# A change to a kernel

A Trainium2 kernel in Tile for eight cores. Each change is traced through the code before it is run; then its result is given, and at the end why.

## The reference

~~~python
import math
import jax, jax.numpy as jnp
from jax import lax
import numpy as np
D_MODEL = 1024
BATCH = 1
SEQ = 512
DEPTH = 1
HEAD_DIM = 64
N_HEADS_MOBA = 8
N_HEADS_SB = 8
WIDTH_MOBA = N_HEADS_MOBA * HEAD_DIM
WIDTH_SB = N_HEADS_SB * HEAD_DIM
MOBA_BLOCK = 256
MOBA_TOPK = 3
MOBA_Q_CHUNK = 16
SB_Q_BLOCK = 128
REL_BUCKETS = 32
REL_MAX_DIST = 128
NORM_EPS = 1e-6
NEG_INF = -1e30
PROJ_SPLITS = [WIDTH_MOBA] * 4 + [WIDTH_SB] * 4 + [D_MODEL] * 2
IN_WIDTH = sum(PROJ_SPLITS)
SPLIT_POINTS = [int(c) for c in np.cumsum(PROJ_SPLITS)[:-1]]
kernel_name = "hybrid_moba_stickbreaking_block"
def rms_norm(x, w):
    xf = x.astype(jnp.float32)
    y = xf * lax.rsqrt(jnp.mean(xf * xf, axis=-1, keepdims=True) + NORM_EPS)
    return (y * w.astype(jnp.float32)).astype(x.dtype)
def split_heads(t, n_heads):
    b, s, _ = t.shape
    return t.reshape(b, s, n_heads, HEAD_DIM).transpose(0, 2, 1, 3)
def merge_heads(t):
    b, h, s, dh = t.shape
    return t.transpose(0, 2, 1, 3).reshape(b, s, h * dh)
def t5_bucket(dist):
    n = jnp.maximum(dist, 0)
    max_exact = REL_BUCKETS // 2
    nf = jnp.maximum(n, 1).astype(jnp.float32)
    large = max_exact + (jnp.log(nf / max_exact) / math.log(REL_MAX_DIST / max_exact)
                         * (REL_BUCKETS - max_exact)).astype(jnp.int32)
    large = jnp.minimum(large, REL_BUCKETS - 1)
    return jnp.where(n < max_exact, n, large)
def moba_attention(q, k, v, rel_bias):
    b, h, s, dh = q.shape
    nb = -(-s // MOBA_BLOCK)
    s_pad = nb * MOBA_BLOCK
    top = min(MOBA_TOPK, nb)
    scale = dh ** -0.5
    pad = ((0, 0), (0, 0), (0, s_pad - s), (0, 0))
    q, k, v = jnp.pad(q, pad), jnp.pad(k, pad), jnp.pad(v, pad)
    k_blk = k.reshape(b, h, nb, MOBA_BLOCK, dh)
    v_blk = v.reshape(b, h, nb, MOBA_BLOCK, dh)
    k_mean = jnp.mean(k_blk.astype(jnp.float32), axis=3)
    n_chunks = s_pad // MOBA_Q_CHUNK
    q_chunks = q.reshape(b, h, n_chunks, MOBA_Q_CHUNK, dh).transpose(2, 0, 1, 3, 4)
    bi = jnp.arange(b)[:, None, None, None]
    hi = jnp.arange(h)[None, :, None, None]
    offs = jnp.arange(MOBA_BLOCK)
    blk_ids = jnp.arange(nb)
    def one_chunk(args):
        qc, ci = args
        t = ci * MOBA_Q_CHUNK + jnp.arange(MOBA_Q_CHUNK)
        cur = (ci * MOBA_Q_CHUNK) // MOBA_BLOCK
        gate = jnp.einsum('bhqd,bhnd->bhqn', qc.astype(jnp.float32), k_mean)
        gate = jnp.where(blk_ids < cur, gate, NEG_INF)
        _, idx = lax.top_k(gate, top)
        valid = idx < cur
        k_sel = k_blk[bi, hi, idx]
        v_sel = v_blk[bi, hi, idx]
        pos_sel = idx[..., None] * MOBA_BLOCK + offs
        bias_sel = rel_bias[hi[..., None], t5_bucket(t[:, None, None] - pos_sel)]
        logit_sel = jnp.einsum('bhqd,bhqjkd->bhqjk', qc, k_sel).astype(jnp.float32) * scale + bias_sel
        logit_sel = jnp.where(valid[..., None], logit_sel, NEG_INF).reshape(b, h, MOBA_Q_CHUNK, top * MOBA_BLOCK)
        k_own = lax.dynamic_index_in_dim(k_blk, cur, axis=2, keepdims=False)
        v_own = lax.dynamic_index_in_dim(v_blk, cur, axis=2, keepdims=False)
        dist_own = t[:, None] - (cur * MOBA_BLOCK + offs)[None, :]
        bias_own = rel_bias[:, t5_bucket(dist_own)]
        logit_own = jnp.einsum('bhqd,bhkd->bhqk', qc, k_own).astype(jnp.float32) * scale + bias_own
        logit_own = jnp.where(dist_own >= 0, logit_own, NEG_INF)
        p = jax.nn.softmax(jnp.concatenate([logit_sel, logit_own], axis=-1), axis=-1).astype(v.dtype)
        p_sel = p[..., :top * MOBA_BLOCK].reshape(b, h, MOBA_Q_CHUNK, top, MOBA_BLOCK)
        p_own = p[..., top * MOBA_BLOCK:]
        return (jnp.einsum('bhqjk,bhqjkd->bhqd', p_sel, v_sel)
                + jnp.einsum('bhqk,bhkd->bhqd', p_own, v_own))
    out = lax.map(one_chunk, (q_chunks, jnp.arange(n_chunks)))
    out = out.transpose(1, 2, 0, 3, 4).reshape(b, h, s_pad, dh)
    return out[:, :, :s]
def stick_breaking_attention(q, k, v):
    s_len = q.shape[2]
    scale = q.shape[-1] ** -0.5
    outs = []
    for i in range(s_len // SB_Q_BLOCK):
        t0, t1 = i * SB_Q_BLOCK, (i + 1) * SB_Q_BLOCK
        z = jnp.einsum('bhqd,bhkd->bhqk', q[:, :, t0:t1], k[:, :, :t1]).astype(jnp.float32) * scale
        past = jnp.arange(t1)[None, :] < (t0 + jnp.arange(SB_Q_BLOCK))[:, None]
        log_1m = jnp.where(past, jax.nn.log_sigmoid(-z), 0.0)
        shifted = jnp.concatenate([log_1m[..., 1:], jnp.zeros_like(log_1m[..., :1])], axis=-1)
        suffix = lax.cumsum(shifted, axis=3, reverse=True)
        w = jnp.where(past, jnp.exp(jax.nn.log_sigmoid(z) + suffix), 0.0).astype(v.dtype)
        outs.append(jnp.einsum('bhqk,bhkd->bhqd', w, v[:, :, :t1]))
    return jnp.concatenate(outs, axis=2)
def setup_float32(seed: int = 0) -> dict:
    key = jax.random.key(0)
    ks = jax.random.split(key, 10)
    f32 = jnp.float32
    x = jax.random.normal(ks[0], (BATCH, SEQ, D_MODEL), f32)
    norm_w = 1.0 + 0.02 * jax.random.normal(ks[1], (DEPTH, D_MODEL), f32)
    w_in = jax.random.normal(ks[2], (DEPTH, D_MODEL, IN_WIDTH), f32) * D_MODEL ** -0.5
    merge_gate_b = 0.01 * jax.random.normal(ks[3], (DEPTH, 2 * D_MODEL), f32)
    q_norm_w = 1.0 + 0.02 * jax.random.normal(ks[4], (DEPTH, HEAD_DIM), f32)
    k_norm_w = 1.0 + 0.02 * jax.random.normal(ks[5], (DEPTH, HEAD_DIM), f32)
    rel_bias = 0.2 * jax.random.normal(ks[6], (N_HEADS_MOBA, REL_BUCKETS), f32)
    w_up_moba = jax.random.normal(ks[7], (DEPTH, WIDTH_MOBA, D_MODEL), f32) * WIDTH_MOBA ** -0.5
    w_up_sb = jax.random.normal(ks[8], (DEPTH, WIDTH_SB, D_MODEL), f32) * WIDTH_SB ** -0.5
    w_out = jax.random.normal(ks[9], (DEPTH, D_MODEL, D_MODEL), f32) * D_MODEL ** -0.5
    return {"x": x, "norm_w": norm_w, "w_in": w_in, "merge_gate_b": merge_gate_b,
            "q_norm_w": q_norm_w, "k_norm_w": k_norm_w, "rel_bias": rel_bias,
            "w_up_moba": w_up_moba, "w_up_sb": w_up_sb, "w_out": w_out}
def reference_float32(x, norm_w, w_in, merge_gate_b, q_norm_w, k_norm_w, rel_bias, w_up_moba, w_up_sb, w_out):
    for l in range(DEPTH):
        h = rms_norm(x, norm_w[l])
        proj = h @ w_in[l]
        qa, ka, va, za, qb, kb, vb, zb, gl_a, gl_b = jnp.split(proj, SPLIT_POINTS, axis=-1)
        qa = rms_norm(split_heads(qa, N_HEADS_MOBA), q_norm_w[l])
        ka = rms_norm(split_heads(ka, N_HEADS_MOBA), k_norm_w[l])
        oa = moba_attention(qa, ka, split_heads(va, N_HEADS_MOBA), rel_bias)
        ob = stick_breaking_attention(split_heads(qb, N_HEADS_SB), split_heads(kb, N_HEADS_SB),
                                      split_heads(vb, N_HEADS_SB))
        ya = (merge_heads(oa) * jax.nn.silu(za)) @ w_up_moba[l]
        yb = (merge_heads(ob) * jax.nn.silu(zb)) @ w_up_sb[l]
        gb = merge_gate_b[l]
        y = jax.nn.sigmoid(gl_a + gb[:D_MODEL]) * ya + jax.nn.sigmoid(gl_b + gb[D_MODEL:]) * yb
        x = x + y @ w_out[l]
    return x
_drawn_inputs = setup_float32
def setup_float32(seed=0):
    import zlib
    import numpy as np
    out = dict(_drawn_inputs(seed))
    spreads = {}
    factors = {'norm_w': 7.659,
     'merge_gate_b': 42.633,
     'q_norm_w': 8.0,
     'k_norm_w': 8.0,
     'rel_bias': 6.823}
    for name, (base, spread) in spreads.items():
        noise = np.random.default_rng([zlib.crc32(name.encode()), seed]).standard_normal(out[name].shape)
        drawn = base * np.exp(spread * noise) if base else spread * noise
        out[name] = __import__('jax').numpy.asarray(drawn.astype(out[name].dtype))
    for name, factor in factors.items():
        out[name] = (out[name] * factor).astype(out[name].dtype)
    return out
def setup_inputs():
    return {k: jnp.asarray(v).astype(jnp.bfloat16) for k, v in setup_float32(0).items()}
def reference(**inputs):
    out = reference_float32(**{k: v.astype(jnp.float32) for k, v in inputs.items()})
    return jax.tree.map(lambda v: v.astype(jnp.bfloat16), out)
~~~

## The kernel

This version passes the check below.

~~~python
import math
import ml_dtypes
import numpy as np
import concourse.bass as bass
from concourse import mybir
from concourse.libnrt import PhysicalAddress, get_dma_mask_from_physical, logical_to_physical_core_id
BF = mybir.dt.bfloat16
F32 = mybir.dt.float32
F32R = mybir.dt.float32r
A = mybir.AluOpType
AF = mybir.ActivationFunctionType
AX = mybir.AxisListType
NEG = -1e30
EPS = 1e-6
GROUPS = [list(range(8))]
NW = 384
def input_shard_spec():
    return {"rel_bias": (("core_a", "core_b", "hbm"), None)}
def _bucket(n):
    if n < 16:
        return max(n, 0)
    v = 16 + int(np.float32(np.log(np.float32(n) / np.float32(16.0))) / np.float32(math.log(8.0)) * np.float32(16))
    return min(v, 31)
def _onehot():
    oh = np.zeros((33, NW), np.float32)
    for m in range(NW):
        dist = 255 - m
        oh[32 if dist < 0 else _bucket(dist), m] = 1.0
    oh[31] -= 1.0
    return oh.astype(ml_dtypes.bfloat16)
def kernel(tc, ins, outs):
    nc = tc.nc
    V, S, G, T = nc.vector, nc.scalar, nc.gpsimd, nc.tensor
    nc.scalar.preload_act_table_set("natural_log_exp_and_others")
    oh_dram = nc.inline_tensor(_onehot(), name="onehot_buckets")
    with (
        tc.sbuf_pool(name="sb", bufs=1) as sb,
        tc.psum_pool(name="ps", bufs=8) as pp,
        tc.tile_pool(name="dr", bufs=1, space=bass.MemoryType.DRAM) as dr,
    ):
        def ps(name, dt=F32, n=512):
            return pp.tile([128, n], dt, name=name, tag="b")
        def st(shape, dt, name):
            return sb.tile(shape, dt, name=name)
        x0 = ins["x"][0]
        nw8 = st([8, 128], BF, "nw8")
        rbc = st([32, 1], BF, "rbc")
        qkn = st([128, 1], BF, "qkn")
        rb = st([33, 1], BF, "rb")
        xT = st([128, 8, 512], BF, "xT")
        wqk, wv, wz = (st([128, 8, 2, 64], BF, n) for n in ("wqk", "wv", "wz"))
        wqkb = st([128, 8, 128], BF, "wqkb")
        wg = st([128, 8, 256], BF, "wg")
        oh = st([33, NW], BF, "oh")
        gsm = st([128, 2], BF, "gsm")
        row = st([1, NW], F32R, "row")
        xmy = st([128, 4, 128], BF, "xmy")
        wup = st([128, 8, 1024], BF, "wup")
        wout = [st([128, 8, 256], BF, f"wout{c}") for c in range(4)]
        hT = st([128, 256], F32R, "hT")
        win = ins["w_in"][0].rearrange("(t p) (s c) -> p t s c", p=128, c=512)
        wing = ins["w_in"][0].rearrange("(t p) (s c) -> p t s c", p=128, c=1024)
        ident = st([128, 128], BF, "ident")
        warm = st([128, 512], BF, "warm")
        ones = st([128, 128], BF, "ones")
        blkr = st([128, 128], F32R, "blkr")
        epsr = st([128, 128], F32R, "epsr")
        flip = st([128, 128], F32R, "flip")
        smask = st([128, 256], BF, "smask")
        nincl = st([128, 128], F32R, "nincl")
        nones = st([128, 128], F32R, "nones")
        qm, km, qs, ks = (st([128, 512], F32R, n) for n in ("qm", "km", "qs", "ks"))
        vv = st([128, 4, 128], BF, "vv")
        xr = st([128, 8, 512], F32R, "xr")
        xsq = st([128, 8, 512], BF, "xsq")
        wqkr = st([128, 8, 128], F32R, "wqkr")
        xb = st([128, 8, 512], BF, "xb")
        xh = st([128, 8, 512], BF, "xh")
        nwf = st([128, 8], F32, "nwf")
        og = [st([128, 8, 256], BF, f"og{c}") for c in range(2)]
        qknf = st([128, 1], F32, "qknf")
        nwb = st([128, 8], BF, "nwb")
        R = st([128, 512], F32, "R")
        mcol = st([128, 4], F32R, "mcol")
        identr = st([128, 128], F32R, "identr")
        rcol = st([128, 4], F32, "rcol")
        sq = st([128, 512], F32R, "sq")
        rq = st([128, 512], F32, "rq")
        HS = [slice(0, 256), slice(256, 512)]
        QT = [slice(i * 128, (i + 1) * 128) for i in range(4)]
        def scale_w(eng, dst, src, k0, k1):
            n = dst.shape[2]
            eng.tensor_tensor(dst[:, k0:k1, :], src[:, k0:k1].rearrange("p t g c -> p t (g c)"),
                              nwb[:, k0:k1].unsqueeze(2).broadcast_to([128, k1 - k0, n]), op=A.mult)
        E = mybir.EngineType
        with tc.manual_schedule(engines={E.SP, E.PE, E.DVE, E.Activation, E.Pool}):
            nc.sync.dma_start_transpose(out=xT[:, 0:4, :], in_=x0[:, 0:512])
            nc.sync.dma_start_transpose(out=xT[:, 4:8, :], in_=x0[:, 512:1024])
            pid = nc.sync.partition_id()
            rbd = ins["rel_bias"][:, :]
            def load_w(eng, p, w, s0, s1):
                for g, s in enumerate((s0, s1)):
                    eng.dma_start(out=w[:, :, g] if len(w.shape) == 4 else w[:, :, g * 64:(g + 1) * 64],
                                  in_=win[:, :, s, bass.ds(p * 64, 64)])
            gpid = nc.gpsimd.partition_id()
            apid = nc.scalar.partition_id()
            def load_g(eng, p, w, g, s, ks):
                eng.dma_start(out=w[:, ks, g], in_=win[:, ks, s, bass.ds(p * 64, 64)])
            load_g(G, gpid, wqk, 0, 0, slice(0, 4))
            load_g(S, apid, wqk, 1, 1, slice(0, 4))
            S.dma_start(out=nw8[:], in_=ins["norm_w"][0].rearrange("(t p) -> t p", p=128))
            S.dma_start(out=rbc[0:32, :], in_=rbd.rearrange("o r -> r o"))
            load_g(G, gpid, wqk, 0, 0, slice(4, 8))
            load_g(S, apid, wqk, 1, 1, slice(4, 8))
            V.memset(warm[:], 0.0)
            S.dma_start(out=oh[:], in_=oh_dram[:, :])
            load_w(nc.sync, pid, wv, 2, 6)
            load_w(nc.sync, pid, wz, 3, 7)
            G.memset(ident[:], 0.0)
            G.affine_select(out=ident[:], in_=ident[:], compare_op=A.not_equal, fill=1.0, base=0,
                            pattern=[[-1, 128]], channel_multiplier=1)
            load_w(G, gpid, wqkb, 4, 5)
            V.memset(rb[:], NEG)
            V.memset(ones[:], 1.0)
            V.memset(blkr[:].bitcast(F32), 0.0)
            V.memset(blkr[0:64, 0:64].bitcast(F32), 1.0 / 64)
            V.memset(blkr[64:128, 64:128].bitcast(F32), 1.0 / 64)
            V.memset(nones[:].bitcast(F32), -1.0)
            V.memset(smask[:], 0.0)
            V.tensor_copy(identr[:], ident[:])
            V.tensor_scalar(epsr[:], ident[:], EPS, None, op0=A.mult)
            def mk_xb(k):
                V.tensor_scalar(xb[:, k, :], xT[:, k, :], nwf[:, k:k + 1], None, op0=A.mult)
            p_w = ps("p_w")
            def warmup(n, p_w=p_w):
                for _ in range(n):
                    T.matmul(p_w[:], lhsT=warm[:, 0:128], rhs=warm[:], start=True, stop=True)
            warmup(9)
            p_s = pp.tile([128, 8], BF, name="p_s", tag="b")
            T.transpose(p_s[:], nw8[:], ident[0:8, 0:8])
            V.tensor_copy(xr[:, 0, :], xT[:, 0, :])
            V.tensor_copy(nwb[:], p_s[:])
            V.tensor_copy(nwf[:], p_s[:])
            V.tensor_scalar(rb[0:32, :], rbc[0:32, :], 8.0, None, op0=A.mult)
            V.tensor_copy(xr[:, 1, :], xT[:, 1, :])
            G.tensor_copy(xr[:, 2, :], xT[:, 2, :])
            warmup(2)
            def bias_row2():
                rd = row[:].bitcast(F32)
                nc.sync.dma_start(out=qkn[0:64, :], in_=ins["q_norm_w"].rearrange("o r -> r o"))
                nc.sync.dma_start(out=qkn[64:128, :], in_=ins["k_norm_w"].rearrange("o r -> r o"))
                nc.sync.dma_start(out=hT[:].bitcast(F32), in_=bass.AP(rd.tensor, rd.offset, [list(rd.ap[0]), [1, 128], [1, 256]]))
            wov = ins["w_out"][0].rearrange("(t p) d -> p t d", p=128)
            def load_out(c, t0=0, t1=8):
                nc.sync.dma_start(out=wout[c][:, t0:t1, :], in_=wov[:, t0:t1, c * 256:(c + 1) * 256])
            def late_loads():
                bias_row2()
                for g in range(2):
                    nc.sync.dma_start(out=wg[:, :, g * 128:(g + 1) * 128],
                                      in_=wing[:, :, 4 + g, bass.ds(pid * 128, 128)])
                for h in range(2):
                    nc.sync.dma_start(out=xmy[h * 64:(h + 1) * 64],
                                      in_=x0[bass.ds(pid * 64, 64), :].rearrange("p (c h f) -> p c h f", h=2, f=128)[:, :, h])
                nc.sync.dma_start(out=wup[0:64], in_=ins["w_up_moba"][0].rearrange("(h p) d -> p h d", p=64))
                nc.sync.dma_start(out=wup[64:128], in_=ins["w_up_sb"][0].rearrange("(h p) d -> p h d", p=64))
                load_out(0)
                load_out(1)
            p_qk, p_sc = ps("p_qk"), ps("p_sc")
            def mm(p, w, rhs, k, lo=0):
                T.matmul(p[:], lhsT=w[:, k, lo:lo + 128], rhs=rhs[:, k, :], start=(k == 0), stop=(k == 7))
            def mm_sc(k):
                if k == 0:
                    T.matmul(p_sc[:, 0:4], lhsT=warm[:, 0:128], rhs=warm[:, 0:4], start=True, stop=False)
                for t in range(4):
                    T.matmul(p_sc[:, t:t + 1], lhsT=xsq[:, k, QT[t]], rhs=ones[:, 0:1], start=False, stop=False)
                if k == 6:
                    T.matmul(p_sc[:, 0:4], lhsT=warm[:, 0:128], rhs=warm[:, 0:4], start=False, stop=True)
            for k in range(7):
                S.activation(xsq[:, k, :], xT[:, k, :], AF.Square)
            mm_sc(0)
            mm_sc(1)
            for k in range(0, 4, 2):
                scale_w(V, wqkr, wqk, k, k + 2)
            V.tensor_copy(xr[:, 3, :], xT[:, 3, :])
            V.tensor_copy(xr[:, 4, :], xT[:, 4, :])
            for g in range(2):
                V.tensor_tensor(wqkr[:, 4:8, g * 64:(g + 1) * 64], wqk[:, 4:8, g],
                                nwb[:, 4:8].unsqueeze(2).broadcast_to([128, 4, 64]), op=A.mult)
            V.tensor_tensor(xsq[:, 7, :], xT[:, 7, :], xT[:, 7, :], op=A.mult)
            for k in range(5, 8):
                G.tensor_copy(xr[:, k, :], xT[:, k, :])
            G.memset(flip[:].bitcast(F32), 0.0)
            G.affine_select(out=flip[:].bitcast(F32), in_=flip[:].bitcast(F32), compare_op=A.not_equal, fill=1.0, base=-127,
                            pattern=[[1, 128]], channel_multiplier=1)
            for c in range(2):
                m = smask[:, c * 128:(c + 1) * 128]
                G.affine_select(out=m, in_=m, compare_op=A.is_gt, fill=NEG, base=0,
                                pattern=[[1, 128]], channel_multiplier=-1)
            G.memset(nincl[:].bitcast(F32), -1.0)
            G.affine_select(out=nincl[:].bitcast(F32), in_=nincl[:].bitcast(F32), compare_op=A.is_ge, fill=0.0,
                            base=0, pattern=[[-1, 128]], channel_multiplier=1)
            mm(p_qk, wqkr, xr, 0)
            mm(p_qk, wqkr, xr, 1)
            mm_sc(2)
            mm(p_qk, wqkr, xr, 2)
            mm(p_qk, wqkr, xr, 3)
            mm_sc(3)
            mm_sc(4)
            p_r0 = ps("p_r0")
            T.matmul(p_r0[0:1, 0:NW], lhsT=rb[:], rhs=oh[:], start=True, stop=True)
            S.copy(row[:], p_r0[0:1, 0:NW])
            mm_sc(5)
            mm(p_qk, wqkr, xr, 4)
            mm(p_qk, wqkr, xr, 5)
            mm_sc(7)
            mm_sc(6)
            mm(p_qk, wqkr, xr, 6)
            mm(p_qk, wqkr, xr, 7)
            for k in range(3):
                mk_xb(k)
            V.tensor_scalar(mcol[:], p_sc[:, 0:4], 1.0 / 1024, EPS, op0=A.mult, op1=A.add)
            for h in range(2):
                S.activation(sq[:, HS[h]], p_qk[:, HS[h]], AF.Square)
            late_loads()
            for k in range(3, 8):
                mk_xb(k)
            V.tensor_copy(qknf[:], qkn[:])
            p_qkb = ps("p_qkb")
            mrow = [mcol[:, t:t + 1].broadcast_to([128, 128]) for t in range(4)]
            p_mse = ps("p_mse")
            p_ms = [ps("p_ms0"), ps("p_ms1")]
            for t in range(4):
                T.matmul(p_mse[:, QT[t]], lhsT=mrow[t], rhs=identr[:], start=True, stop=True)
            mm(p_qkb, wqkb, xb, 0)
            for h in range(2):
                T.matmul(p_ms[h][:, 0:256], lhsT=blkr[:], rhs=sq[:, HS[h]], start=True, stop=False)
                for t in range(2):
                    T.matmul(p_ms[h][:, QT[t]], lhsT=mrow[2 * h + t], rhs=epsr[:], start=False, stop=(t == 1))
            for k in range(1, 8):
                mm(p_qkb, wqkb, xb, k)
            S.activation(R[:], p_mse[:], AF.Ln)
            S.activation(rcol[:], mcol[:].bitcast(F32), AF.Ln)
            for h in range(2):
                S.activation(rq[:, HS[h]], p_ms[h][:, 0:256], AF.Ln)
            for h in range(2):
                S.activation(rq[:, HS[h]], rq[:, HS[h]], AF.Exp, scale=-0.5)
            S.activation(R[:], R[:], AF.Exp, scale=-0.5)
            S.activation(rcol[:], rcol[:], AF.Exp, scale=-0.5)
            S.preload_act_table_set("softplus")
            for h in range(2):
                V.scalar_tensor_tensor(qm[0:64, HS[h]], in0=p_qk[0:64, HS[h]], scalar=qknf[0:64, :],
                                       in1=rq[0:64, HS[h]], op0=A.mult, op1=A.mult)
                V.scalar_tensor_tensor(km[0:64, HS[h]], in0=p_qk[64:128, HS[h]], scalar=qknf[64:128, :],
                                       in1=rq[64:128, HS[h]], op0=A.mult, op1=A.mult)
            V.scalar_tensor_tensor(qs[64:128, :], in0=p_qkb[0:64, :], scalar=0.125, in1=R[0:64, :],
                                   op0=A.mult, op1=A.mult)
            V.tensor_tensor(ks[64:128, :], p_qkb[64:128, :], R[64:128, :], op=A.mult)
            mgb = ins["merge_gate_b"].rearrange("o (g d) -> (o g) d", g=2)
            G.dma_start(out=gsm[:], in_=mgb[:, bass.ds(gpid * 128, 128)].rearrange("g p -> p g"))
            for k in range(8):
                G.tensor_tensor(xh[:, k, :], xb[:, k, :], R[:], op=A.mult)
            for c in range(2):
                G.memset(og[c][:], 0.0)
            p_v = ps("p_v")
            def mm_v(t):
                for k in range(8):
                    T.matmul(p_v[:, QT[t]], lhsT=xb[:, k, QT[t]], rhs=wv[:, k].rearrange("p g c -> p (g c)"),
                             start=(k == 0), stop=(k == 7))
            p_z = ps("p_z")
            def mm_z(k0, k1):
                for k in range(k0, k1):
                    T.matmul(p_z[:], lhsT=wz[:, k].rearrange("p g c -> p (g c)"), rhs=xb[:, k, :],
                             start=(k == 0), stop=(k == 7))
            mm_z(0, 6)
            zB, sA, zC, zA, sB, sC = (ps(n) for n in ("zB", "sA", "zC", "zA", "sB", "sC"))
            sreg = [sA[:, 0:128], sA[:, 128:384], sB[:, 0:384], sC[:, 0:512]]
            def zmm(out, t, c0, start):
                T.matmul(out, lhsT=ks[64:128, QT[t]], rhs=qs[64:128, c0:512], start=start, stop=False)
            def smm(i, start):
                T.matmul(sreg[i], lhsT=qm[0:64, QT[i]], rhs=km[0:64, 0:128 * (i + 1)], start=start, stop=False)
            def near(i, stop=True):
                n, w = 128 * (i + 1), 128 * min(i + 1, 2)
                T.matmul(sreg[i][:, n - w:n], lhsT=flip[:], rhs=hT[:, 256 - w:256], start=False, stop=stop)
            zmm(zB[:, 128:512], 1, 128, True)
            smm(1, True)
            smm(0, False)
            zmm(zB[:, 0:128], 3, 384, False)
            T.matmul(zB[:, 0:256], lhsT=ident[:], rhs=smask[:, 0:256], start=False, stop=True)
            near(1, False)
            near(0)
            zmm(zC[:, 0:256], 2, 256, True)
            smm(2, True)
            T.matmul(zC[:, 0:128], lhsT=ident[:], rhs=smask[:, 0:128], start=False, stop=True)
            zmm(zA[:], 0, 0, True)
            smm(3, True)
            T.matmul(zA[:, 0:128], lhsT=ident[:], rhs=smask[:, 0:128], start=False, stop=True)
            near(2)
            near(3)
            zreg = {"B": (zB[:, 0:512], slice(0, 512)), "C": (zC[:, 0:256], slice(512, 768)),
                    "A": (zA[:, 0:512], slice(768, 1280))}
            spos = {3: slice(0, 128), 1: slice(128, 512), 2: slice(512, 768), 0: slice(768, 1280)}
            sp = st([128, 1280], F32R, "sp")
            wT = st([128, 1280], BF, "wT")
            def suffix(b, later):
                for out, j in later:
                    T.matmul(out, lhsT=nones[:], rhs=sp[:, spos[j]], start=False, stop=False, skip_group_check=True)
                T.matmul(zreg[b][0], lhsT=nincl[:], rhs=sp[:, zreg[b][1]], start=False, stop=True,
                         skip_group_check=True)
            def weights(b):
                S.activation(wT[:, zreg[b][1]], zreg[b][0], AF.Exp)
            for b in "BCA":
                S.activation(sp[:, zreg[b][1]], zreg[b][0], AF.Softplus)
            S.preload_act_table_set("exp_and_others")
            zs = st([128, 512], F32, "zs")
            sg = st([128, 512], F32, "sg")
            sz = st([128, 512], F32, "sz")
            mx = st([128, 4], F32, "mx")
            den = st([128, 4], F32, "den")
            P = [st([128, 128 * (i + 1)], BF, f"P{i}") for i in range(4)]
            pT = st([128, 10, 128], BF, "pT")
            def rowmax(i):
                V.reduce_max(mx[:, i:i + 1], sreg[i], axis=AX.X)
                V.tensor_scalar(mx[:, i:i + 1], mx[:, i:i + 1], -0.125, None, op0=A.mult)
            mm_z(6, 8)
            for i in range(4):
                rowmax(i)
            V.tensor_tensor(zs[:], p_z[:], R[:], op=A.mult)
            suffix("C", [(zC[:, 128:256], 3)])
            suffix("B", [(zB[:, 384:512], 3), (zB[:, 256:512], 2)])
            suffix("A", [(zA[:, 384:512], 3), (zA[:, 256:512], 2), (zA[:, 128:512], 1)])
            for i in range(4):
                S.activation(P[i][:], sreg[i], AF.Exp, scale=0.125, bias=mx[:, i:i + 1], accum_out=den[:, i:i + 1])
            for b in "CBA":
                weights(b)
            for i in range(4):
                V.reciprocal(den[:, i:i + 1], den[:, i:i + 1])
                V.tensor_scalar(P[i][:], P[i][:], den[:, i:i + 1], None, op0=A.mult)
            off = (0, 1, 3, 6)
            PT = [pp.tile([128, 8, 128], BF, name=f"PT{c}", tag="b") for c in range(2)]
            def tr(i):
                for j in range(i + 1):
                    T.transpose(PT[i // 2][:, off[i] + j - (3 if i >= 2 else 0), :], P[i][:, QT[j]], ident[:])
            def evac(c):
                b0, n = ((0, 3), (3, 7))[c]
                V.tensor_copy(pT[:, b0:b0 + n, :], PT[c][:, 0:n, :])
            p_g = [ps("p_g0"), ps("p_g1")]
            gsrc = st([128, 2, 8, 64], BF, "gsrc")
            gbf = st([128, 2], F32, "gbf")
            def gate_logits(g, k0, k1):
                for k in range(k0, k1):
                    mm(p_g[g], wg, xh, k, g * 128)
            def gate_tanh(g):
                S.activation(gsrc[:, g].rearrange("p s f -> p (s f)"), p_g[g][:], AF.Tanh, scale=0.5,
                             bias=gbf[:, g:g + 1])
            V.tensor_scalar(gbf[:], gsm[:], 0.5, None, op0=A.mult)
            mm_v(0)
            mm_v(1)
            mm_v(2)
            tr(0)
            tr(1)
            evac(0)
            mm_v(3)
            tr(2)
            tr(3)
            V.tensor_tensor(vv[:], p_v[:].rearrange("p (t c) -> p t c", t=4),
                            rcol[:].unsqueeze(2).broadcast_to([128, 4, 128]), op=A.mult)
            evac(1)
            gate_logits(0, 0, 5)
            S.activation(sg[:], zs[:], AF.Tanh, scale=0.5)
            p_oab = ps("p_oab")
            ob = p_oab[64:128, :]
            T.matmul(ob[:, 128:512], lhsT=vv[:, 1, 64:128], rhs=wT[:, spos[1]], start=True, stop=False)
            T.matmul(ob[:, 256:512], lhsT=vv[:, 2, 64:128], rhs=wT[:, spos[2]], start=False, stop=False)
            T.matmul(ob[:, 384:512], lhsT=vv[:, 3, 64:128], rhs=wT[:, spos[3]], start=False, stop=False)
            T.matmul(ob[:, 128:512], lhsT=vv[:, 0, 64:128], rhs=wT[:, 896:1280], start=False, stop=True)
            T.matmul(ob[:, 0:128], lhsT=vv[:, 0, 64:128], rhs=wT[:, 768:896], start=True, stop=True)
            def pv(i):
                for j in range(i + 1):
                    T.matmul(p_oab[0:64, QT[i]], lhsT=vv[:, j, 0:64], rhs=pT[:, off[i] + j, :], start=(j == 0), stop=(j == i))
            for i in range(4):
                pv(i)
            V.scalar_tensor_tensor(sz[:], in0=sg[:], scalar=1.0, in1=zs[:], op0=A.add, op1=A.mult)
            osrc = st([128, 8, 64], BF, "osrc")
            V.scalar_tensor_tensor(osrc[:].rearrange("p s f -> p (s f)"), in0=p_oab[:], scalar=0.5, in1=sz[:],
                                   op0=A.mult, op1=A.mult)
            V.tensor_copy(wout[2][0:1, 0, 0:1], osrc[0:1, 0, 0:1])
            V.tensor_copy(wout[2][0:1, 4, 0:1], osrc[0:1, 0, 0:1])
            gate_logits(0, 5, 8)
            gate_tanh(0)
            gate_logits(1, 0, 8)
            gate_tanh(1)
            act = st([128, 8, 64], BF, "act")
            gate = st([128, 2, 8, 64], BF, "gate")
            with tc.collective(replica_groups=GROUPS, shared_outs=[act[:], gate[:]], sems=3) as cc:
                inc = cc.remote_dma_broadcast_einops(act[:], osrc[:], remote_sem=cc.sems[0],
                                                     rearrange="R p S f -> S p R f")
                ginc = [cc.remote_dma_broadcast_einops(gate[:, g], gsrc[:, g], remote_sem=cc.sems[1 + g],
                                                       rearrange="R p S f -> S p R f") for g in range(2)]
                cc.wait_inc(cc.sems[0], inc, acquire=[act[:]])
                for g in range(2):
                    cc.wait_inc(cc.sems[1 + g], ginc[g], acquire=[gate[:, g]])
            load_out(2, 0, 4)
            load_out(2, 4, 8)
            gs = st([128, 512], BF, "gs")
            base = st([128, 8, 64], BF, "base")
            late = st([128, 8, 64], BF, "late")
            y = st([128, 8, 64], BF, "y")
            gf = gate[:].rearrange("p g s f -> p g (s f)")
            basef, latef, yf = (t[:].rearrange("p s f -> p (s f)") for t in (base, late, y))
            ysb = [st([128, 512], BF, f"ysb{g}") for g in range(2)]
            for q in range(4):
                pair = [ps(f"p_ya{q}"), ps(f"p_yb{q}")]
                for d2 in range(2):
                    d = 2 * q + d2
                    for h in range(8):
                        for rows, p in ((slice(0, 64), pair[0]), (slice(64, 128), pair[1])):
                            T.matmul(p[:, d2 * 64:(d2 + 1) * 64], lhsT=wup[rows, h, d * 128:(d + 1) * 128],
                                     rhs=act[rows, h, :], start=(h == 0), stop=(h == 7))
                cs = slice(q * 128, (q + 1) * 128)
                S.copy(ysb[0][:, cs], pair[0][:, 0:128])
                S.activation(ysb[1][:, cs], pair[1][:, 0:128], AF.Copy, scale=0.5)
                if q == 0:
                    V.tensor_scalar(gs[:], gf[:, 0], 0.5, 0.5, op0=A.mult, op1=A.add)
                    for t0 in (0, 4):
                        V.tensor_copy(wout[3][0:1, t0, 0:1], gsrc[0:1, 1, 0, 0:1])
                        load_out(3, t0, t0 + 4)
                if q < 2:
                    V.tensor_tensor(basef[:, cs], ysb[0][:, cs], gs[:, cs], op=A.mult)
                    V.tensor_tensor(basef[:, cs], basef[:, cs], ysb[1][:, cs], op=A.add)
            b3 = slice(384, 512)
            a1, a2 = slice(0, 256), slice(256, 384)
            V.tensor_tensor(latef[:, a1], ysb[1][:, a1], gf[:, 1, a1], op=A.mult)
            G.tensor_tensor(latef[:, a2], ysb[1][:, a2], gf[:, 1, a2], op=A.mult)
            V.tensor_tensor(basef[:, a2], ysb[0][:, a2], gs[:, a2], op=A.mult)
            V.tensor_tensor(basef[:, a2], basef[:, a2], ysb[1][:, a2], op=A.add)
            V.tensor_tensor(basef[:, b3], ysb[0][:, b3], gs[:, b3], op=A.mult)
            V.scalar_tensor_tensor(latef[:, b3], in0=gf[:, 1, b3], scalar=1.0, in1=ysb[1][:, b3], op0=A.add, op1=A.mult)
            for hs in (slice(0, 384), b3):
                V.tensor_tensor(yf[:, hs], basef[:, hs], latef[:, hs], op=A.add)
            p_o = [ps(f"p_o{c}") for c in range(4)]
            o = [st([128, 128], BF, f"o{c}") for c in range(4)]
            for c in range(4):
                terms = [(y, d) for d in range(8)]
                if c == 0:
                    terms = [(t, d) for ds in (range(4), range(4, 6), range(6, 8)) for t in (base, late) for d in ds]
                for n, (src, d) in enumerate(terms):
                    for h in range(2):
                        T.matmul(p_o[c][h * 64:(h + 1) * 64, 0:128], lhsT=src[:, d, :],
                                 rhs=wout[c][:, d, h * 128:(h + 1) * 128], start=(n == 0), stop=(n == len(terms) - 1))
                if c:
                    V.tensor_tensor(o[c - 1][:], p_o[c - 1][:, 0:128], xmy[:, c - 1, :], op=A.add)
            V.tensor_tensor(o[3][:], p_o[3][:, 0:128], xmy[:, 3, :], op=A.add)
            ov = outs[0][0].rearrange("(r p) (c f) -> c p r f", p=64, c=4)
            ogs = [og[c // 2][(c % 2) * 64:(c % 2 + 1) * 64] for c in range(4)]
            with tc.collective(replica_groups=GROUPS, shared_outs=ogs, sems=4) as cc:
                for arm in tc.SwitchCoreId([E.Pool, E.SP]):
                    rank = arm.logical % 8
                    base = arm.logical - rank
                    phys = [logical_to_physical_core_id(base + r, arm.node_id_4, trn_type="TRN2") for r in range(8)]
                    dst = PhysicalAddress.from_phys(phys[0], node_id=arm.node_id_4)
                    masks = [get_dma_mask_from_physical(p, phys[0]) for p in phys]
                    for c in range(4):
                        for h in range(2):
                            cc.remote_dma(ogs[c][:, rank, h * 128:(h + 1) * 128], o[c][h * 64:(h + 1) * 64, :],
                                          remote_sem=cc.sems[c], pid=dst.pnc, routing_id=dst.rid,
                                          dma_engine_mask=masks[rank])
                    if rank == 0:
                        for c in range(4):
                            cc.wait_inc(cc.sems[c], 2 * sum(m.bit_count() for m in masks), acquire=[ogs[c]])
                        for c in range(4):
                            nc.sync.dma_start(out=ov[c], in_=ogs[c])
~~~

## The check

Each version is built for the chip and then run in the instruction-level simulator with its race detector on. The run must end, and the outputs must be finite and agree with the reference within bounds. A version can fail by a data race, a semaphore race, a deadlock, NaN or inf, wrong values, a read of memory that it has not written, or a refusal by the build. The simulator fills memory that was never written with NaN and refuses most reads of bytes that still belong to an earlier tile. Tile gives a tile its slot at its first write; tiles of one tag take their slots in the order in which the code first writes them, while other ready work may be reordered; a deadlock over slots is found when the kernel is built.

## Change 1, to the kernel above

~~~diff
--- before.py
+++ after.py
@@ -247,14 +247,16 @@
             S.activation(R[:], R[:], AF.Exp, scale=-0.5)
             S.activation(rcol[:], rcol[:], AF.Exp, scale=-0.5)
             S.preload_act_table_set("softplus")
-            for h in range(2):
+            def qk_moba(h):
                 V.scalar_tensor_tensor(qm[0:64, HS[h]], in0=p_qk[0:64, HS[h]], scalar=qknf[0:64, :],
                                        in1=rq[0:64, HS[h]], op0=A.mult, op1=A.mult)
                 V.scalar_tensor_tensor(km[0:64, HS[h]], in0=p_qk[64:128, HS[h]], scalar=qknf[64:128, :],
                                        in1=rq[64:128, HS[h]], op0=A.mult, op1=A.mult)
+            qk_moba(0)
             V.scalar_tensor_tensor(qs[64:128, :], in0=p_qkb[0:64, :], scalar=0.125, in1=R[0:64, :],
                                    op0=A.mult, op1=A.mult)
             V.tensor_tensor(ks[64:128, :], p_qkb[64:128, :], R[64:128, :], op=A.mult)
+            qk_moba(1)
             mgb = ins["merge_gate_b"].rearrange("o (g d) -> (o g) d", g=2)
             G.dma_start(out=gsm[:], in_=mgb[:, bass.ds(gpid * 128, 128)].rearrange("g p -> p g"))
             for k in range(8):
@@ -272,7 +274,7 @@
                     T.matmul(p_z[:], lhsT=wz[:, k].rearrange("p g c -> p (g c)"), rhs=xb[:, k, :],
                              start=(k == 0), stop=(k == 7))
             mm_z(0, 6)
-            zB, sA, zC, zA, sB, sC = (ps(n) for n in ("zB", "sA", "zC", "zA", "sB", "sC"))
+            sA, zB, zC, zA, sB, sC = (ps(n) for n in ("sA", "zB", "zC", "zA", "sB", "sC"))
             sreg = [sA[:, 0:128], sA[:, 128:384], sB[:, 0:384], sC[:, 0:512]]
             def zmm(out, t, c0, start):
                 T.matmul(out, lhsT=ks[64:128, QT[t]], rhs=qs[64:128, c0:512], start=start, stop=False)
@@ -325,16 +327,23 @@
             for i in range(4):
                 rowmax(i)
             V.tensor_tensor(zs[:], p_z[:], R[:], op=A.mult)
+            for t in range(4):
+                mm_v(t)
             suffix("C", [(zC[:, 128:256], 3)])
             suffix("B", [(zB[:, 384:512], 3), (zB[:, 256:512], 2)])
-            suffix("A", [(zA[:, 384:512], 3), (zA[:, 256:512], 2), (zA[:, 128:512], 1)])
             for i in range(4):
                 S.activation(P[i][:], sreg[i], AF.Exp, scale=0.125, bias=mx[:, i:i + 1], accum_out=den[:, i:i + 1])
             for b in "CBA":
                 weights(b)
-            for i in range(4):
+            def norm(i):
                 V.reciprocal(den[:, i:i + 1], den[:, i:i + 1])
                 V.tensor_scalar(P[i][:], P[i][:], den[:, i:i + 1], None, op0=A.mult)
+            norm(0)
+            norm(1)
+            V.tensor_tensor(vv[:], p_v[:].rearrange("p (t c) -> p t c", t=4),
+                            rcol[:].unsqueeze(2).broadcast_to([128, 4, 128]), op=A.mult)
+            norm(2)
+            norm(3)
             off = (0, 1, 3, 6)
             PT = [pp.tile([128, 8, 128], BF, name=f"PT{c}", tag="b") for c in range(2)]
             def tr(i):
@@ -353,19 +362,15 @@
                 S.activation(gsrc[:, g].rearrange("p s f -> p (s f)"), p_g[g][:], AF.Tanh, scale=0.5,
                              bias=gbf[:, g:g + 1])
             V.tensor_scalar(gbf[:], gsm[:], 0.5, None, op0=A.mult)
-            mm_v(0)
-            mm_v(1)
-            mm_v(2)
             tr(0)
             tr(1)
+            suffix("A", [(zA[:, 384:512], 3), (zA[:, 256:512], 2), (zA[:, 128:512], 1)])
             evac(0)
-            mm_v(3)
+            gate_logits(0, 0, 2)
             tr(2)
             tr(3)
-            V.tensor_tensor(vv[:], p_v[:].rearrange("p (t c) -> p t c", t=4),
-                            rcol[:].unsqueeze(2).broadcast_to([128, 4, 128]), op=A.mult)
             evac(1)
-            gate_logits(0, 0, 5)
+            gate_logits(0, 2, 5)
             S.activation(sg[:], zs[:], AF.Tanh, scale=0.5)
             p_oab = ps("p_oab")
             ob = p_oab[64:128, :]
~~~

### Trace

1. Hunks in diff order.
 - `qk_moba(h)`: the two DVE writes of `qm`/`km` half 1 move after `qs` and `ks`; touches bank `p_qk`, `rq`, `qknf`.
 - The tuple of `ps(...)` calls is reordered to `sA, zB, ...`; PSUM tag `b`.
 - All four `mm_v(t)` move before the suffix matmuls; bank `p_v`.
 - `suffix("A", ...)` leaves the place before the `P[i]` exponentials and goes after `tr(1)`; bank `zA`, tile `sp`.
 - `norm(i)` wraps the reciprocal and scaling; `vv` moves between `norm(1)` and `norm(2)`.
 - `gate_logits(0, 0, 5)` is split into (0,2) before `tr(2)` and (2,5) after `evac(1)`; bank `p_g0`.

2. `qk_moba`. Is any half read before it is written? `smm(1)` reads `qm` columns 128:256 and `km` 0:256, which is half 0. `smm(0)` reads columns 0:128. `smm(2)` reads `qm` 256:384 and `km` 0:384, so it needs half 1, which is traced earlier, right after `ks`. Each DVE operand has the same form as before: one PSUM tensor, one SBUF tensor, one [64,1] scalar on in1's partitions. No instruction has two SBUF tensor inputs in different quadrants. Closed by the two calls `qk_moba(0)` and `qk_moba(1)`, both above `mm_z(0, 6)`.

3. Slots of tag `b`, eight of them, in order of first write: `p_w`1, `p_s`2, `p_sc`3, `p_qk`4, `p_r0`5, `p_mse`6, `p_qkb`7, `p_ms0`8, `p_ms1`, `p_z`, `zB`, `sA`, `zC`, `sB`, `zA`, `sC`, `p_v`, `PT0`, `p_g0`, `PT1`, `p_oab`, `p_g1`. The tuple swap leaves the first writes alone: `zmm(zB[:, 128:512], ...)` still precedes `smm(1, True)`. At `p_v` the live set is `p_z`, `zB`, `sA`, `zC`, `sB`, `zA`, `sC`, `p_v`: exactly 8, and the earlier tiles have had their last reads (`p_ms1` by its Ln, `p_qk` by `qk_moba(1)`).

4. Can `PT0` or `p_g0` wait for ever? `PT0` can take the slot of `p_z`, whose last reader `zs` sits on DVE before `norm(0)` and needs only `mm_z(6, 8)`. `p_g0` needs one more slot: `p_v` (freed by `vv`, whose data come from `mm_v` and `rcol` and which sits on DVE after `norm(1)`), `sA` (freed by the `P[1]` exponential) or `zB` (freed by `weights("B")`). On ScalarE the last two come after the three softplus calls, and they wait for the row maxima on DVE; none of these waits for a later PE instruction. `PT1` and `p_oab` follow from `sA`, `sB`, `sC`, `zC` likewise. No cycle appears.

5. `mm_v` and `vv`. `p_v` is written in four groups of 8 matmuls, `start=(k == 0)`. A start at t=1 clears the bits of the whole bank, but the Trainium skill's PSUM page says bits are cleared, not data, and group t=0 is already complete, so its 128 columns survive. `vv` is traced after all four groups and before its first read in the `ob` matmuls. Closed by position.

6. `gate_logits(0, 0, 2)` opens the `p_g0` group with k=0,1; `tr(2)` and `tr(3)` write `PT1`, another bank; k=2,3,4 and later 5,6,7 add on. No other start falls in that bank. Inputs `xh[:, k]` and `wg` are traced far earlier. Closed.

7. `norm(i)`: `P[0..3]` and `den` are written by the ScalarE exponentials before. `tr(0)` needs `norm(0)`, `tr(2)` needs `norm(2)`, all traced above. Closed.

8. `suffix("A")`. Who reads `zA` and when? The reader of the finished sum is `weights("A")`: `S.activation(wT[:, zreg[b][1]], zreg[b][0], AF.Exp)`. After the change the order of the text is: `suffix("C")`, `suffix("B")`, the four `P[i]` exponentials, `for b in "CBA": weights(b)`, the norms, `tr(0)`, `tr(1)`, `suffix("A")`. Does a definition or a deferred call move the weights later? `weights(b)` is called at once in the loop; the diff leaves that loop in place as context. So the read of `zA` is now traced before the suffix writes it.

9. What does dependency tracking do with that? Dependencies come from access history in trace order. The read by `weights("A")` therefore depends on the last earlier writes of `zA`: `zmm(zA[:], 0, 0, True)` and the mask matmul. The suffix matmuls become a write after a read and wait for the exponential. Everything is ordered, so no race; the suffix result in `zA` is then read by nobody.

10. What value goes into `wT[:, 768:1280]`? Region A is key tile 0 against queries 0..511. Intended: exp(z − softplus sums, the diagonal included), at most 1. Now: exp(z) alone, with the -1e30 mask giving 0 on the non-past part of the first 128 columns.

11. How large is z? `norm_w` is about 7.66, `w_in` entries have variance 1/1024, and h has entries of about 7.66, so entries of `qb` and `kb` have a spread of about 7.66; these heads get no q/k norm. A dot product over 64 entries spreads about 58.7 × 8 = 470, and times 0.125 gives about 59. `qs` carries the 0.125 and `R` the row norm. Float32 exp overflows near 88.7, which is about 1.5 standard deviations. With 128 keys × 384 unmasked queries plus a triangle, several percent of the entries are above it, on each core.

12. Where do those go? The Exp overflows to inf in bf16 `wT`. Then `T.matmul(ob[:, 128:512], lhsT=vv[:, 0, 64:128], rhs=wT[:, 896:1280], ...)` multiplies inf with `vv` of both signs, giving inf − inf = NaN in nearly every query column past the first few. `osrc` takes `p_oab`, is broadcast, and enters every up-projection contraction, so the output rows hold NaN. Regions B and C remain right: their suffixes precede their weights.

13. Forecast. The slot changes, the `p_v` move and the gate split close. The one fault is that `suffix("A")` now follows its reader `weights("A")`, certain on every schedule. It builds and runs ordered, and the missing subtraction lets exp overflow, so a non-finite value is met first; finite wrong values would be the outcome only if z stayed below 88, which the input scale excludes.

Verdict before the run: it produces NaN or inf (chance of passing: 2 in 100).

### Result

The version produced NaN or inf.

~~~text
concourse.bass_interp.WorkerFailure: Worker process crashed during simulation: 1 (exit code 1), 2 (exit code 1), 3 (exit code 1), 4 (exit code 1), 5 (exit code 1), 6 (exit code 1), 7 (exit code 1), 8 (exit code 1)
Worker 1 raised bass_rust.NonfiniteError: dt.float32@zA_368_set:[[512, 128], [1, 512]]_acted has 3781 nonfinite elements, 5.76934814453125%
(The other workers' errors are in this exception's `raised`, and on stderr.)
~~~

## Trying a fix

Steps 8 to 11 found this. Worker 1's message gives `zA`, 128 by 512 in float32, with 3781 nonfinite of 65,536 elements, 5.77 percent; `acted` is likely the output of the Exp in `weights("A")`. That read must follow `suffix("A")`, which can stay after `tr(1)`.

~~~diff
--- before.py
+++ after.py
@@ -334,5 +334,5 @@
             for i in range(4):
                 S.activation(P[i][:], sreg[i], AF.Exp, scale=0.125, bias=mx[:, i:i + 1], accum_out=den[:, i:i + 1])
-            for b in "CBA":
+            for b in "CB":
                 weights(b)
             def norm(i):
@@ -366,4 +366,5 @@
             tr(1)
             suffix("A", [(zA[:, 384:512], 3), (zA[:, 256:512], 2), (zA[:, 128:512], 1)])
+            weights("A")
             evac(0)
             gate_logits(0, 0, 2)
~~~

The Exp of `zA` now reads the sums that `suffix("A")` completes, and `wT[:, 768:1280]` is still written before the `ob` matmuls. The new risk is `zA` keeping its slot longer. `PT0` can use that of `p_z`, and `suffix("A")` needs only `sp` and the softplus reads, so no cycle forms: `p_g0`, `PT1`, `p_oab` and `p_g1` have slots from `p_v`, `zB`, `sA`, `zC`, `sB` and `sC`. A hidden second fault is the remaining doubt. Chance of passing: 92 in 100.

The patched version was refused by the build.

~~~text
[INTERNAL_ERROR] [NCC_INLA001] Unhandled exception with message: === BIR verification failed ===
Reason: Instruction output is consumed by FP32r matmult I-376 but is not rounded to FP32r
Instruction: I-239
Opcode: TensorScalarAffineSelect
Instruction Source: (TensorScalarAffineSelect: I-239)Source Kernel "test_kernel:timed_kernel"File "kernel.py",line 193
~~~

### A second try, on top of the first

The message no longer names `zA`, so the first cause is not contradicted; a build refusal shows instead. It calls I-239 a `TensorScalarAffineSelect` at line 193, feeding an FP32r matmult, I-376. Counted in the printed kernel, line 193 is the `G.affine_select` that writes `flip[:].bitcast(F32)`. The matmuls that read `flip` are those of `near(i)`, so I-376 is likely one. The bitcast makes the output plain float32, hence unrounded. The change edits neither line, and the text does not show why the original build accepted them. `nincl` has the same form and feeds `suffix`. A repair has to write both through an instruction with an F32R output. A bf16 staging tile and `G.tensor_copy` do so, as `ident` and `identr` already do with `V.tensor_copy`, and 0, 1 and -1 are exact.

~~~diff
--- before.py
+++ after.py
@@ -190,14 +190,18 @@
             for k in range(5, 8):
                 G.tensor_copy(xr[:, k, :], xT[:, k, :])
-            G.memset(flip[:].bitcast(F32), 0.0)
-            G.affine_select(out=flip[:].bitcast(F32), in_=flip[:].bitcast(F32), compare_op=A.not_equal, fill=1.0, base=-127,
+            flipb = st([128, 128], BF, "flipb")
+            ninclb = st([128, 128], BF, "ninclb")
+            G.memset(flipb[:], 0.0)
+            G.affine_select(out=flipb[:], in_=flipb[:], compare_op=A.not_equal, fill=1.0, base=-127,
                             pattern=[[1, 128]], channel_multiplier=1)
+            G.tensor_copy(flip[:], flipb[:])
             for c in range(2):
                 m = smask[:, c * 128:(c + 1) * 128]
                 G.affine_select(out=m, in_=m, compare_op=A.is_gt, fill=NEG, base=0,
                                 pattern=[[1, 128]], channel_multiplier=-1)
-            G.memset(nincl[:].bitcast(F32), -1.0)
-            G.affine_select(out=nincl[:].bitcast(F32), in_=nincl[:].bitcast(F32), compare_op=A.is_ge, fill=0.0,
+            G.memset(ninclb[:], -1.0)
+            G.affine_select(out=ninclb[:], in_=ninclb[:], compare_op=A.is_ge, fill=0.0,
                             base=0, pattern=[[-1, 128]], channel_multiplier=1)
+            G.tensor_copy(nincl[:], ninclb[:])
             mm(p_qk, wqkr, xr, 0)
             mm(p_qk, wqkr, xr, 1)
~~~

Both matrices now come from a Pool copy with an F32R output, the form that `xr` already uses, and their values are unchanged. The two staging tiles add 512 bytes per partition, and the SBUF tiles sum to roughly 170 KiB of about 208. The remaining risk is that the verifier also objects to another bitcast write, such as the DMA into `hT` or the memset of `nones`, since its reason for accepting the original build is not shown. Chance of passing: 77 in 100.

The patched version passed the check.

The pass confirms the first cause: `suffix("A")` now precedes its reader and stays below `tr(1)`, so the change keeps its aim. The patched version was not run on a chip. That "a repair has to write both" is unproven: the original build accepted both bitcasts, the message names `flip`'s alone, and no run tested the `nincl` hunk alone. "Roughly 170 KiB" recounts to about 160. The DMA into `hT` and the memset of `nones` have the same bitcast form and passed. The staging copies leave the values of `flip` and `nincl` as they were, so that hunk only meets the verifier's rule and repairs no wrong result; the fault in `zA` is cured by the moved `weights("A")`.

## Why change 1 failed

The rule comes from the code: Tile takes dependencies from trace order, so the Exp of a PSUM region reads what the matmuls traced above it have left. Before the change all three `suffix` calls stood above the loop `for b in "CBA":`, and that position alone protected `zA`.

The second fault has its rule in the message: the output of an instruction like this `TensorScalarAffineSelect` that an FP32r matmult consumes must be rounded to FP32r by the instruction that writes it; the memset of `nones` and the DMA into `hT` passed with the same bitcast form. `G.tensor_copy(flip[:], flipb[:])` has an F32R output; `flip[:].bitcast(F32)` had not. Why the original build accepted that line stays open.

On a chip the run would be harmed too, as the printed code shows (not run): the same order gives `wT[:, 768:1280]` unsubtracted, overflowing weights, which the `ob` matmuls consume. The checker only stops at the Exp, before that use.

The trace in hindsight. Steps 8 to 11 decided it. Step 8 placed the Exp of `zA` before its suffix matmuls, and step 9 made that an ordered write after a read, so no race was expected.

Recounted: 7.66² × 8 × 0.125 is about 59 (√64 = 8), and 88.7 / 59 is 1.5. The unmasked entries are 128 × 384 + 128 × 127 / 2 = 57280, and 3781 of them is 6.6%, which fits step 11's "several percent".

The NaN chain of step 12 through `p_oab` and `osrc` was not seen in a run. The first result shows that the slots of steps 3 and 4 made no deadlock, since the simulation began. By the order that the check gives, the build comes before the run, so step 13's "It builds" held for this version. The first try, which moves only `weights("A")`, was refused over a line that neither it nor the change edits; nothing printed shows why.

The patched version ran to the end with the moved `mm_v`, the split gate and the `qk_moba` order in it, as steps 2 and 5 to 7 expected, though none was tested alone.

To carry over. When a change moves an in-place PSUM accumulation past other code, find each reader that needs the finished sum and check that it is still traced after the last accumulating write to the elements it reads; Tile orders a misplaced pair without complaint.
